# A change to a kernel

A Trainium2 kernel in Tile. Each change is traced through the code before it is run; then its result is given, and at the end why.

## The inputs

From the reference program:

~~~python
D_MODEL = 1024
BATCH = 1
SEQ = 1024
DEPTH = 1
MIX_WIDTH = D_MODEL
ATT_WIDTH = MIX_WIDTH // 2
GMLP_WIDTH = MIX_WIDTH - ATT_WIDTH
ATT_HEAD_DIM = 64
N_ATT_HEADS = ATT_WIDTH // ATT_HEAD_DIM
N_GMLP_GROUPS = 8
GMLP_GROUP_DIM = GMLP_WIDTH // N_GMLP_GROUPS
CHUNK = 128
Q_BLOCK = 128
D_FF = 2816
CONV_WIDTH = 3
EPS = 1e-6
Q_END = ATT_WIDTH
K_END = 2 * ATT_WIDTH
V_END = 3 * ATT_WIDTH
U_END = V_END + GMLP_WIDTH
G_END = U_END + GMLP_WIDTH
IN_COLS = G_END + N_ATT_HEADS
kernel_name = "fox_gmlp_convffn_hybrid"
_drawn_inputs = setup_inputs
def setup_inputs(seed: int = 0) -> dict:
    key = jax.random.key(seed)
    ks = jax.random.split(key, 16)
    f32 = jnp.float32
    x = jax.random.normal(ks[0], (BATCH, SEQ, D_MODEL), f32)
    norm_mix_g = 1.0 + 0.02 * jax.random.normal(ks[1], (DEPTH, D_MODEL), f32)
    w_in = jax.random.normal(ks[2], (DEPTH, D_MODEL, IN_COLS), f32) * D_MODEL ** -0.5
    b_forget = 2.0 + 0.5 * jax.random.normal(ks[3], (DEPTH, N_ATT_HEADS), f32)
    gmlp_norm_g = 1.0 + 0.02 * jax.random.normal(ks[4], (DEPTH, GMLP_WIDTH), f32)
    w_spatial = jax.random.normal(ks[5], (DEPTH, N_GMLP_GROUPS, CHUNK, CHUNK), f32) * CHUNK ** -0.5
    b_spatial = 1.0 + 0.1 * jax.random.normal(ks[6], (DEPTH, N_GMLP_GROUPS, CHUNK), f32)
    w_out = jax.random.normal(ks[7], (DEPTH, MIX_WIDTH, D_MODEL), f32) * MIX_WIDTH ** -0.5
    norm_ffn_g = 1.0 + 0.02 * jax.random.normal(ks[8], (DEPTH, D_MODEL), f32)
    w_up = jax.random.normal(ks[9], (DEPTH, D_MODEL, 2 * D_FF), f32) * D_MODEL ** -0.5
    conv_w = jax.random.normal(ks[10], (DEPTH, CONV_WIDTH, 2 * D_FF), f32) * CONV_WIDTH ** -0.5
    conv_b = 0.01 * jax.random.normal(ks[11], (DEPTH, 2 * D_FF), f32)
    w_down = jax.random.normal(ks[12], (DEPTH, D_FF, D_MODEL), f32) * D_FF ** -0.5
    norm_final_g = 1.0 + 0.02 * jax.random.normal(ks[13], (D_MODEL,), f32)
    return {"x": x, "norm_mix_g": norm_mix_g, "w_in": w_in, "b_forget": b_forget,
            "gmlp_norm_g": gmlp_norm_g, "w_spatial": w_spatial, "b_spatial": b_spatial,
            "w_out": w_out, "norm_ffn_g": norm_ffn_g, "w_up": w_up, "conv_w": conv_w,
            "conv_b": conv_b, "w_down": w_down, "norm_final_g": norm_final_g}
def setup_inputs(seed=0):
    import zlib
    import numpy as np
    out = dict(_drawn_inputs(seed))
    spreads = {}
    factors = {'norm_mix_g': 3.543,
     'gmlp_norm_g': 8.0,
     'norm_ffn_g': 4.552,
     'conv_b': 22.153,
     'norm_final_g': 7.537}
    for name, (base, spread) in spreads.items():
        noise = np.random.default_rng([zlib.crc32(name.encode()), seed]).standard_normal(out[name].shape)
        drawn = base * np.exp(spread * noise) if base else spread * noise
        out[name] = __import__('jax').numpy.asarray(drawn.astype(out[name].dtype))
    for name, factor in factors.items():
        out[name] = (out[name] * factor).astype(out[name].dtype)
    return out
~~~

## The kernel

This version passes the check below. Parts that the changes do not touch are left out, as marked.

~~~python
from contextlib import ExitStack
import concourse.bass as bass
import concourse.tile as tile
from concourse import mybir
from concourse.masks import make_identity
from concourse._compat import with_exitstack
F32 = mybir.dt.float32
F32R = mybir.dt.float32r
BF16 = mybir.dt.bfloat16
AF = mybir.ActivationFunctionType
ALU = mybir.AluOpType
AX = mybir.AxisListType
P = 128
EPS = 1e-6
BIG = 3.0e38
NFF = 22
WARM = 11
FILLS = {(-1, j): 1 for j in (5, 3, 2)} | {(h, s): 1 for h in range(6) for s in ((0, 2, 4) if h == 0 else (1, 4))}
FCFG = ("b", 4, 4)
C_G1, C_BS, C_CW = 0, 8, 16
C_CB = C_CW + 44 * 3
C_N = C_CB + 44
class Line:
    def __init__(self, eng, tc):
        self.eng, self.tc, self.on, self.last = eng, tc, False, None
# ... lines 26 to 31 left out
            def behind(*args, **kw):
                r = f(*args, **kw)
                after(self.tc, r, floor)
                return r
            return behind
        def call(*args, **kw):
            r = f(*args, **kw)
            if self.last is not None:
                after(self.tc, r, self.last)
            self.last = r
            return r
        return call
def after(tc, later, earlier):
    tc.add_manual_dep(later.ins, earlier.ins.name, mybir.DependencyInfo(
        mybir.DependencyClass.NoSync, mybir.DependencyReason.DATA), reason="order")
@with_exitstack
def block_kernel(ctx: ExitStack, tc: tile.TileContext, xT, xtok, wuv, wv0, wv1, wqk, cpk, bfv,
# ... lines 49 to 51 left out
    cst = ctx.enter_context(tc.tile_pool(name="cst", bufs=1))
    sml = ctx.enter_context(tc.tile_pool(name="sml", bufs=4))
    early = tc.alloc_tile_pool(name="early", bufs=1)
    raws = tc.alloc_tile_pool(name="raws", bufs=1, side="right")
    late = tc.alloc_tile_pool(name="late", bufs=1, side="right")
    drm = ctx.enter_context(tc.tile_pool(name="drm", bufs=1, space=bass.MemoryType.DRAM))
    FILL = FILLS
    FTAG, FB, BB = FCFG
    psa = tc.alloc_tile_pool(name="psa", bufs=4, space=bass.MemoryType.PSUM)
    uid = [0]
    def nm(s):
        uid[0] += 1
        return f"{s}_{uid[0]}"
    BUFS = {"x1": 2, "x2": 2, "t3": 1, "t2": 1, "t01": 1, "V": 4, "H": 4, "wy": 2, "gg": 2,
            "pt": 3, "G": 4, "A": 2, "whl": 4, "raw": 4}
    LATE = ("A", "G", "whl", "pt")
    def sb(tag, shape, dt=F32):
        return (raws if tag == "raw" else late if tag in LATE else early).tile(shape, dt, tag=tag, bufs=BUFS[tag], name=nm(tag))
    def bank():
        return psa.tile([P, 512], F32, tag="b", bufs=BB, name=nm("pb"))
    def fbank():
        return psa.tile([P, 512], F32, tag=FTAG, bufs=FB, name=nm("pf"))
    def sbank():
        return psa.tile([P, 512], F32, tag="s", name=nm("ps"))
    def f32(ap):
        return ap.bitcast(F32)
    cp = cst.tile([P, C_N], F32, name="cp")
    g1 = cst.tile([P, 8], F32, name="g1")
    act.dma_start(out=g1, in_=cpk[:, C_G1:C_G1 + 8])
    bs = cp[:, C_BS:C_BS + 8]
    eps = cst.tile([P, 1], F32, name="eps")
    one = cst.tile([P, 1], F32, name="one")
    lim = cst.tile([P, 1], F32, name="lim")
    dve.memset(eps, EPS)
    warm = sb("gg", [P, 512], BF16)
    dve.memset(warm, 0.0)
    act.activation(lim, eps, AF.Copy)
    wps = sbank()
    for _ in range(WARM):
# ... lines 91 to 93 left out
    ident = cst.tile([P, P], F32, name="ident")
    make_identity(nc, ident)
    maskb = cst.tile([P, P], BF16, name="maskb")
    pool.memset(maskb, 0.0)
    pool.affine_select(out=maskb, in_=maskb, pattern=[[-1, P]], compare_op=ALU.is_ge,
                       fill=BIG, base=0, channel_multiplier=1)
    pad = cst.tile([P, 17], F32, name="pad")
    dve.memset(pad, 0.0)
    zf = cst.tile([P, 8, 17], F32, name="zf")
    rstd1 = cst.tile([P, 8], F32, name="rstd1")
    ss1 = cst.tile([P, 8], F32, name="ss1")
    qd = drm.tile([8, 2, 64, 1024], F32, name="qd")
    kd = drm.tile([8, 2, 64, 1024], F32, name="kd")
    rbd = drm.tile([8, P], F32, name="rbd")
    ncr = drm.tile([8, 1024], F32, name="ncr")
    ncd = drm.tile([2, 8, 1024], F32, name="ncd")
    oned = drm.tile([2, 1024], F32, name="oned")
    vd = drm.tile([2, P, 4, 256], F32, name="vd")
    hpd = drm.tile([8, P, 1024], F32, name="hpd")
    h2d = drm.tile([8, P, 1024], F32, name="h2d")
    hx = drm.tile([NFF // 2, 8, P, 512], F32, name="hx")
    rsd = drm.tile([8, 8, P], F32, name="rsd")
    def split_w(src, hl, hi_eng="act", lo_eng="dve"):
        h, l = hl
        if hi_eng == "act":
            act.copy(h, src)
        elif hi_eng == "pool":
            pool.tensor_copy(h, src)
        else:
            dve.tensor_copy(h, src)
        eng = dve if lo_eng == "dve" else pool
        return eng.tensor_tensor(out=l, in0=src, in1=f32(h), op=ALU.subtract)
    gates = {}
    def behind(inst, key):
        if key in gates:
            after(tc, inst, gates[key])
    def xset(tags):
        return [sb(t, [P, 2, 2, 512], F32R) for t in tags]
    RAW = {n: [sb(t, [P, 2, 512]) for t in tags] for n, tags in (
        ("x21", ("V", "V")), ("x11", ("H", "H")), ("x22", ("x1", "x2")), ("x12", ("t3", "t2")))}
    XS = {n: xset(tags) for n, tags in (("B11", ("V", "V")), ("T2", ("H", "H")), ("B21", ("x1", "x2")))}
    def xs(n, hl, k):
        return XS[n][k // 2][:, hl, k % 2, :]
    def x2(n, hl, j):
        return XS[n][j][:, hl, :, :]
    def gk(k):
        return g1[:, k:k + 1]
    def xr(n, k):
        return RAW[n][k // 2][:, k % 2, :]
    def load_x(n, k, row, hf):
        sp.dma_start(out=xr(n, k), in_=xT[row * P:(row + 1) * P, hf * 512:hf * 512 + 512])
    lo, hi = slice(0, 512), slice(512, 1024)
    RTAG = ("wy", "wy", "whl", "whl", "whl", "whl")
    rn = [0]
    def ring(dt=F32R, n=512):
        rn[0] += 1
        return sb(RTAG[(rn[0] - 1) % 6], [P, 2, n], dt)
    def psq(tag):
        return psa.tile([P, 512], F32, tag="s" if tag in "ab" else "b", bufs=4, name=nm("q" + tag))
    def own(n, src, k, row):
        act.activation(xs(n, 0, k), src, AF.Copy, scale=gk(row))
        dve.scalar_tensor_tensor(out=xs(n, 1, k), in0=src, scalar=gk(row), in1=f32(xs(n, 0, k)),
                                 op0=ALU.mult, op1=ALU.subtract)
    def hl_of(n, j, src):
        act.copy(x2(n, 0, j), src)
        dve.tensor_tensor(out=x2(n, 1, j), in0=src, in1=f32(x2(n, 0, j)), op=ALU.subtract)
    tj = sb("G", [P, 2, 2, 512])
    tmp = [[sb("pt", [P, 2, 512]) for _ in range(3)], [sb("t01", [P, 2, 512]), tj[:, 0], tj[:, 1]]]
    ua = [sb("raw", [P, 2, 512]) for _ in range(4)]
    gb = []
    for k in range(4):
        load_x("x11", k, k, 0)
        sp.dma_start(out=ua[k][:, 0, :], in_=wuv[k, :, 0, :])
    sp.dma_start(out=cp, in_=cpk)
    for k in range(4):
        load_x("x21", k, 4 + k, 0)
        sp.dma_start(out=ua[k][:, 1, :], in_=wuv[k, :, 1, :])
    for k in range(4):
        load_x("x12", k, k, 1)
    for k in range(4):
        load_x("x22", k, 4 + k, 1)
    wl = sb("A", [P, 3, 2, 264])
    for k in range(3):
        sp.dma_start(out=wl[:, k], in_=wv0[k])
    wl3 = [sb("gg", [P, 264]) for _ in range(2)]
    for i in range(2):
        sp.dma_start(out=wl3[i], in_=wv0[3, :, i, :])
    for p_ in range(2):
        t = sb("G", [P, 2, 2, 512])
        for j in range(2):
            sp.dma_start(out=t[:, j], in_=wuv[2 * p_ + j, :, 2:4, :])
            gb.append(t[:, j])
    vgt = [sb("G", [P, 4, 512]) for _ in range(2)]
    ut = [sb("A", [P, 4, 512]) for _ in range(2)]
    def tsplit(src, gate=None, n=512, tag=None):
        w = sb(tag, [P, 2, n], F32R) if tag else ring(n=n)
        d = split_w(src, (w[:, 0], w[:, 1]))
        if gate:
            behind(d, gate)
        return w
    def tmul(banks, w, n, k, first, apart=False, ms_=range(4), own=True):
        ops = [(m, c) for m in ms_ for c in range(3)]
        for m, c in sorted(ops, key=lambda o: (o[1] > 0, o)) if apart else ops:
            ms = slice(m * P, (m + 1) * P)
            xi, wi = ((0, 0), (0, 1), (1, 0))[c]
            pe.matmul(banks[m], xs(n, xi, k)[:, ms], w[:, wi, :], start=(first and k == 0 and c == 0 and (own or m % 2 == 0)),
                      stop=(k == 3 and c == 2), skip_group_check=True)
    def tprod(banks, src, n, first):
        for k in range(4):
            tmul(banks, tsplit(src(k)), n, k, first)
    def gelu(t, tt):
        act.activation(t, t, AF.Gelu_apprx_tanh, scale=rstd1[:, tt:tt + 1])
    B = [bank() for _ in range(4)]
    S = [sbank() for _ in range(4)]
    act.on = dve.on = True
    for k in range(4):
        own("B11", xr("x11", k), k, k)
        tmul(B, tsplit(ua[k][:, 0, :]), "B11", k, True, apart=(k == 0))
    for k in range(4):
        own("B21", xr("x21", k), k, 4 + k)
        tmul(S, tsplit(ua[k][:, 1, :]), "B21", k, True)
    for m in range(4):
        act.copy(vgt[0][:, m, :], B[m])
    for j in range(2):
        dve.tensor_tensor(out=tmp[j][0], in0=RAW["x11"][j], in1=RAW["x12"][j], op=ALU.subtract)
    def half(banks):
        return [b[:, 0:264] for b in banks]
    def values_low(k):
        for i, n in ((0, "B11"), (1, "B21")):
            tmul(half(B), tsplit(wl[:, k, i, :] if k < 3 else wl3[i], n=264), n, k, i == 0)
    def keep(banks, hf):
        t = ring(F32).rearrange("p a (b c) -> p (a b) c", c=256)
        for m in range(4):
            act.copy(t[:, m, :], banks[m][:, 0:256])
            act.copy(zf[:, 4 * hf + m, 0:8], banks[m][:, 256:264])
        sp.dma_start(out=vd[hf], in_=t)
    def t2_of(j):
        t1, t2, t3 = tmp[j]
        for c in range(2):
            k = 2 * j + c
            act.activation(t3[:, c], xr("x22", k), AF.Copy, scale=gk(4 + k))
            dve.scalar_tensor_tensor(out=t2[:, c], in0=t1[:, c], scalar=gk(k), in1=t3[:, c],
                                     op0=ALU.mult, op1=ALU.add)
    values_low(0)
    t2_of(0)
    values_low(1)
    t2_of(1)
    hl_of("T2", 0, tmp[0][1])
    hl_of("T2", 1, tmp[1][1])
    values_low(2)
    for m in range(4):
        dve.tensor_tensor(out=ut[0][:, m, :], in0=S[m], in1=vgt[0][:, m, :], op=ALU.add)
    values_low(3)
    xq = sb("A", [P, 2, 1024])
    def squares(*tts):
        for tt in tts:
            t = xq[:, tt % 2, :]
            sp.dma_start(out=t, in_=xtok[tt * P:(tt + 1) * P, :])
            act.activation(t, t, AF.Square, accum_out=ss1[:, tt:tt + 1])
    s2 = []
    def sum23(k):
        a11, a21, a22 = ua[k][:, 0, :], gb[k][:, 0, :], gb[k][:, 1, :]
        s2.append(sb("gg", [P, 512]))
        dve.tensor_tensor(out=a11, in0=a21, in1=a11, op=ALU.add)
        dve.tensor_tensor(out=s2[k], in0=a11, in1=a22, op=ALU.add)
    def sum4(k):
        a12 = ua[k][:, 1, :]
        dve.tensor_tensor(out=a12, in0=s2[k], in1=a12, op=ALU.add)
    sum23(0)
    sum23(1)
    squares(0)
    tmul(S, tsplit(s2[0]), "T2", 0, True)
    tmul(S, tsplit(s2[1]), "T2", 1, True)
    squares(1, 2)
    for k in (2, 3):
        sum4(k - 2)
        sum23(k)
    for k in (2, 3):
        tmul(S, tsplit(s2[k]), "T2", k, True)
        squares(*((3,) if k == 2 else ()))
    keep(B, 0)
    squares(4)
    B, S = S, B
    for k in range(4):
        dve.scalar_tensor_tensor(out=xr("x12", k), in0=xr("x12", k), scalar=gk(k), in1=tmp[k // 2][2][:, k % 2],
                                 op0=ALU.mult, op1=ALU.subtract)
    XS["T3"] = xset(("x1", "x2"))
    for j in range(2):
        hl_of("T3", j, RAW["x12"][j])
        for k in (2 * j, 2 * j + 1):
            tmul(S, tsplit(ua[k][:, 0, :]), "T3", k, True)
        if j == 0:
            squares(5)
    for w in gb:
        dve.tensor_tensor(out=w[:, 0, :], in0=w[:, 0, :], in1=w[:, 1, :], op=ALU.add)
    XS["T1"] = xset(("H", "H"))
    for k in range(4):
        if k == 3:
            for m in range(4):
                dve.tensor_tensor(out=ut[1][:, m, :], in0=B[m], in1=vgt[0][:, m, :], op=ALU.subtract)
        own("T1", tmp[k // 2][0][:, k % 2], k, k)
        if k in (1, 2):
            squares(5 + k)
    for k in range(4):
        tmul(B, tsplit(gb[k][:, 0, :]), "T1", k, True)
    act.on = dve.on = False
    act.activation(rstd1, ss1, AF.Sqrt, bias=eps[:, 0:1], scale=1.0 / 1024)
    dve.reciprocal(rstd1, rstd1)
    rb = sb("t01", [P, 1024])
    act.dma_start(out=rbd.rearrange("a p -> p a"), in_=rstd1)
    sp.dma_start(out=rb, in_=rbd.rearrange("a b -> (a b)").unsqueeze(0).to_broadcast((P, 1024)))
    for m in range(4):
        gelu(ut[0][:, m, :], m)
    for m in range(4):
        dve.tensor_tensor(out=vgt[1][:, m, :], in0=ut[1][:, m, :], in1=S[m], op=ALU.add)
    for j in range(2):
        t2 = tmp[j][1]
        for c in range(2):
            k = 2 * j + c
            dve.scalar_tensor_tensor(out=t2[:, c], in0=xr("x21", k), scalar=gk(4 + k), in1=t2[:, c],
                                     op0=ALU.mult, op1=ALU.subtract)
    XS["T4"] = xset(("V", "V"))
    for j in range(2):
        hl_of("T4", j, tmp[j][1])
    tprod(S, lambda k: gb[k][:, 1, :], "T4", False)
    XS["B22"] = xset(("t3", "t2"))
    for j in range(2):
        hl_of("B22", j, tmp[j][2])
    sum4(2)
    sum4(3)
    wh = []
    for ks in (range(3), (3,)):
        t = sb("G", [P, len(ks), 2, 264])
        for j, k in enumerate(ks):
            sp.dma_start(out=t[:, j], in_=wv0[k])
            wh.append(t[:, j])
    for m in range(4):
        dve.tensor_tensor(out=vgt[1][:, m, :], in0=vgt[1][:, m, :], in1=B[m], op=ALU.subtract)
    tprod(B, lambda k: ua[k][:, 1, :], "B22", False)
    for m in range(4):
        gelu(vgt[1][:, m, :], 4 + m)
        dve.tensor_tensor(out=vgt[0][:, m, :], in0=ut[1][:, m, :], in1=S[m], op=ALU.add)
        gelu(vgt[0][:, m, :], m)
    def product(ps, w, n, first):
        c = 0
        for k in range(4):
            ks = slice(k * P, (k + 1) * P)
            for wi, xi in ((0, 0), (0, 1), (1, 0)):
                pe.matmul(ps, w[:, wi, ks], xs(n, xi, k), start=(first and c == 0), stop=(c == 11),
                          skip_group_check=True)
                c += 1
    class Weights:
        def __init__(self, i):
            self.a, self.b = sb("raw", [P, 2, 512]), sb("raw", [P, 2, 512])
            sp.dma_start(out=self.a, in_=wqk[i, :, 2:4, :])
            sp.dma_start(out=self.b, in_=wqk[i, :, 0:2, :])
            self.w = {}
            self.src = {"A11": self.a[:, 0, :], "A12": self.a[:, 1, :], "A22": self.b[:, 1, :]}
        def split(self, *names):
            for n in names:
                self.w[n] = tsplit(self.src[n])
        def sums(self):
            a11, a21, a22 = self.a[:, 0, :], self.b[:, 0, :], self.b[:, 1, :]
            s2_ = sb("gg", [P, 512])
            pool.tensor_tensor(out=a11, in0=a21, in1=a11, op=ALU.add)
            pool.tensor_tensor(out=s2_, in0=a11, in1=a22, op=ALU.add)
            pool.tensor_tensor(out=a21, in0=a21, in1=a22, op=ALU.add)
            self.src.update({"S3": a11, "S2": s2_, "S1": a21})
        def last_sum(self):
            a12 = self.a[:, 1, :]
            pool.tensor_tensor(out=a12, in0=self.src["S2"], in1=a12, op=ALU.add)
            self.src["S4"] = a12
    gms = cst.tile([P, 64], F32, name="gms")
    def gate_part(hf, t):
        sq = sb("pt", [P, 2, 512])
        act.activation(sq, vgt[hf][:, t:t + 2, :], AF.Square)
        r = gms[:, hf * 32 + t * 8:hf * 32 + t * 8 + 16]
        dve.tensor_reduce(out=r, in_=sq.rearrange("p t (g d) -> p (t g) d", d=64), axis=AX.X, op=ALU.add)
    def gate_norm():
        act.activation(gms, gms, AF.Sqrt, bias=eps[:, 0:1], scale=1.0 / 64)
        dve.reciprocal(gms, gms)
        for hf in (1, 0):
            for t in (0, 2):
                v3 = vgt[hf][:, t:t + 2, :].rearrange("p t (g d) -> p (t g) d", d=64)
                r = gms[:, hf * 32 + t * 8:hf * 32 + t * 8 + 16]
                dve.tensor_tensor(out=v3, in0=v3, in1=r.unsqueeze(2).to_broadcast((P, 16, 64)), op=ALU.mult)
    gate_part(1, 0)
    gate_part(1, 2)
    S = [bank() for _ in range(4)]
    def values_high(k):
        t = wh[k]
        pool.tensor_tensor(out=t[:, 1, :], in0=t[:, 0, :], in1=t[:, 1, :], op=ALU.add)
        tmul(half(S), tsplit(t[:, 0, :], n=264), "T3", k, True)
        tmul(half(S), tsplit(t[:, 1, :], n=264), "B22", k, False)
    values_high(0)
    values_high(1)
    W = [Weights(0)]
    W[0].split("A11")
    values_high(2)
    W[0].split("A12")
    W[0].sums()
    W[0].last_sum()
    values_high(3)
    keep(S, 1)
    for m in range(4):
        dve.tensor_tensor(out=ut[1][:, m, :], in0=B[m], in1=ut[1][:, m, :], op=ALU.subtract)
        gelu(ut[1][:, m, :], 4 + m)
    gate_part(0, 0)
    gate_part(0, 2)
    gate_norm()
    xu = {}
    def q1(i, tag):
        qa = psq(tag)
        xu[i] = sb("pt", [P, 2, 512])
        product(qa, W[i].w["A11"], "B11", True)
        act.copy(xu[i][:, 0, :], qa)
        return qa
    qa = q1(0, "a")
    q2 = psq("a")
    product(q2, W[0].w["A12"], "B21", True)
    def forget():
        c = sb("gg", [P, 512])
        r = sb("gg", [P, 512], F32R)
        bfb = c[:, 136:144]
        tri, ones = r[:, 0:P], r[:, P:2 * P]
        sp.dma_start(out=bfb, in_=bfv.to_broadcast((P, 8)))
        one128 = one[:, 0:1].to_broadcast((P, P))
        act.copy(ones, one128)
        sp.dma_start(out=oned.rearrange("s (t p) -> (s t) p", p=P), in_=f32(ones[0:16, :]))
        dve.scalar_tensor_tensor(out=tri, in0=maskb, scalar=0.0, in1=ident, op0=ALU.is_gt, op1=ALU.add)
        return c, r
    def forget_sums(c, r):
        bfb, z, e = c[:, 136:144], c[:, 144:208], c[:, 208:272]
        tri, ones, lh, ll = r[:, 0:P], r[:, P:2 * P], r[:, 256:320], r[:, 320:384]
        v3 = lambda t: t.rearrange("p (h t) -> p h t", h=8)
        dve.tensor_tensor(out=v3(z), in0=zf[:, :, 0:8].rearrange("p t h -> p h t"),
                          in1=rstd1.unsqueeze(1).to_broadcast((P, 8, 8)), op=ALU.mult)
        dve.tensor_tensor(out=v3(z), in0=v3(z), in1=bfb.unsqueeze(2).to_broadcast((P, 8, 8)), op=ALU.add)
        dve.scalar_tensor_tensor(out=e, in0=z, scalar=-1.0, in1=z, op0=ALU.mult, op1=ALU.max)
        act.activation(e, e, AF.Exp, scale=-1.0)
        x = act.activation(e, e, AF.Ln, bias=one[:, 0:1])
        after(tc, act.activation(pad[:, 0:1], eps, AF.Exp), x)
        dve.tensor_scalar(out=z, in0=z, scalar1=-1.0, scalar2=0.0, op0=ALU.mult, op1=ALU.max)
        dve.tensor_tensor(out=z, in0=z, in1=e, op=ALU.add)
        dve.tensor_copy(lh, z)
        dve.tensor_tensor(out=ll, in0=z, in1=f32(lh), op=ALU.subtract)
        yield
        ps = bank()
        for o, m in ((64, tri), (128, ones)):
            pe.matmul(ps[:, o:o + 64], m, lh, start=True, stop=False)
            pe.matmul(ps[:, o:o + 64], m, ll, start=False, stop=True)
        whole, run = v3(ps[:, 128:192]), v3(e)
        dve.memset(run[:, :, 0:1], 0.0)
        for tt in range(1, 8):
            dve.tensor_tensor(out=run[:, :, tt:tt + 1], in0=run[:, :, tt - 1:tt], in1=whole[:, :, tt - 1:tt], op=ALU.add)
        dve.tensor_tensor(out=v3(z), in0=v3(ps[:, 64:128]), in1=run, op=ALU.add)
        yield
        pe.transpose(ps[0:64, 192:320], z, ident)
        rows = c[0:64, 272:400]
        act.activation(rows, ps[0:64, 192:320], AF.Copy, scale=-1.0)
        sp.dma_start(out=ncr.rearrange("h (t p) -> (h t) p", p=P), in_=rows)
        yield
    fg = forget()
    tq, tk = sb("G", [P, 2, 1024]), sb("G", [P, 2, 1024])
    def emit(t, dst, i, scale, parts):
        for o in parts:
            dve.scalar_tensor_tensor(out=t[:, 1, o], in0=t[:, 1, o], scalar=scale, in1=rb[:, o],
                                     op0=ALU.mult, op1=ALU.mult)
            act.copy(t[:, 0, o].bitcast(F32R), t[:, 1, o])
            dve.tensor_tensor(out=t[:, 1, o], in0=t[:, 1, o], in1=t[:, 0, o], op=ALU.subtract)
            for j in range(2):
                sp.dma_start(out=dst[2 * i + j].rearrange("s d t -> d s t")[:, :, o], in_=t[j * 64:(j + 1) * 64, :, o])
    def nxt_of(i):
        if i == 3:
            while True:
                yield None
        w = Weights(i + 1)
        W.append(w)
        yield None
        w.split("A11")
        yield q1(i + 1, "a")
        w.sums()
        w.split("S2", "S3", "A12")
        w.last_sum()
        yield None
        yield None
    def qk_step(i, qa, nxt):
        w, t = W[i], xu[i]
        x1, u2 = t[:, 0, :], t[:, 1, :]
        qb = psq("b")
        product(qb, w.w["S2"], "T2", True)
        next(nxt)
        dve.tensor_tensor(out=u2, in0=qb, in1=x1, op=ALU.subtract)
        qc = psq("c")
        product(qc, w.w["S3"], "T3", True)
        dve.tensor_tensor(out=tk[:, 1, hi], in0=u2, in1=qc, op=ALU.add)
        w.split("S1")
        if i > 0:
            product(qa, w.w["A12"], "B21", False)
            act.copy(tq[:, 1, lo], qa)
        else:
            dve.tensor_tensor(out=tq[:, 1, lo], in0=q2, in1=x1, op=ALU.add)
        emit(tq, qd, i, -0.125, (lo,))
        w.split("A22")
        qd_ = psq("d")
        product(qd_, w.w["S1"], "T1", True)
        d = dve.tensor_tensor(out=tk[:, 1, hi], in0=tk[:, 1, hi], in1=qd_, op=ALU.subtract)
        if i == 3:
            gates["keys"] = d
        if i == 0:
            next(fsum)
        elif i == 2:
            gate_gain(1)
        product(qc, w.w["A22"], "T4", False)
        dve.tensor_tensor(out=tk[:, 1, lo], in0=u2, in1=qc, op=ALU.add)
        if i < 3:
            emit(tk, kd, i, 1.0, (lo, hi))
        qa = next(nxt)
        w.split("S4")
        next(nxt)
        product(qd_, w.w["S4"], "B22", False)
        if i == 0:
            next(fsum)
        d = dve.tensor_tensor(out=tq[:, 1, hi], in0=qd_, in1=u2, op=ALU.subtract)
        if i == 3:
            gates["queries"] = d
            emit(tk, kd, i, 1.0, (lo, hi))
        emit(tq, qd, i, -0.125, (hi,))
        return qa
    gg = []
    def gate_gain(hf):
        if not gg:
            gg.append(sb("gg", [P, 512]))
            sp.dma_start(out=gg[0], in_=ggain.to_broadcast((P, 512)))
        for t in (0, 2):
            v = vgt[hf][:, t:t + 2, :]
            behind(dve.tensor_tensor(out=v, in0=v, in1=gg[0].unsqueeze(1).to_broadcast((P, 2, 512)), op=ALU.mult), "queries")
    W[0].split("S2", "S3")
    fsum = forget_sums(*fg)
# ... lines 533 to 536 left out
    for k in range(4):
        t = sb("raw", [P, 2, 256])
        sp.dma_start(out=t, in_=wv1[k])
        wvr.append(t)
    w0 = [tsplit(wvr[k].rearrange("p a b -> p (a b)"), "keys" if k < 2 else "queries", tag="whl") for k in range(4)]
    gate_gain(0)
    vgs = [sb("H", [P, 2, 2, 8, 64], F32R) for _ in range(4)]
    def gate_split(hf):
        for c in range(4):
            src = vgt[hf][:, :, c * P:(c + 1) * P].rearrange("p t (g d) -> p g t d", g=2)
            h = vgs[c][:, 0, :, hf * 4:hf * 4 + 4, :]
            l = vgs[c][:, 1, :, hf * 4:hf * 4 + 4, :]
            act.copy(h, src)
            x = dve.tensor_tensor(out=l, in0=src, in1=f32(h), op=ALU.subtract)
            if hf and c > 1:
                behind(x, "keys")
# ... lines 553 to 555 left out
    V = []
    def evac_v(tt, hf, ps):
        v = V[tt // 2][:, tt % 2, 4 * hf:4 * hf + 4]
        p3 = ps.rearrange("p (h d) -> p h d", h=4)
        x = act.activation(v[:, :, 0, :], p3, AF.Copy, scale=rstd1[:, tt:tt + 1])
        def low():
            dve.scalar_tensor_tensor(out=v[:, :, 1, :], in0=p3, scalar=rstd1[:, tt:tt + 1],
                                     in1=f32(v[:, :, 0, :]), op0=ALU.mult, op1=ALU.subtract)
            return x
        return low
    def kept(hf):
        t = sb("G" if hf else "wy", [P, 4, 256])
        sp.dma_start(out=t, in_=vd[hf])
        for j in range(4):
            if j % 2 == 0:
                V.append(sb("V", [P, 2, 8, 2, 64], F32R))
            x = evac_v(4 * hf + j, 0, t[:, j, :])()
        return x
# ... lines 574 to 576 left out
    def seq(m):
        if order:
            after(tc, m, order[0])
        order[:] = [m]
    queued = []
    def sg_load(hf):
        wrs = []
        for kp in range(2):
            wr = sb("raw", [P, 2, 512])
            queued[:] = [sp.dma_start(out=wr, in_=wos[hf, kp])]
            after(tc, queued[0], loads[0])
            wrs += [wr[:, 0, :], wr[:, 1, :]]
        return wrs
    splits = []
    def sg_split(wr, hi="act"):
        w = sb("whl", [P, 2, 512], F32R)
        splits[:] = [split_w(wr, (w[:, 0], w[:, 1]), hi, "pool")]
        return w
    def spatial_weights():
        wr = sb("pt", [P, 8, P])
        sp.dma_start(out=wr, in_=wsp)
        pool.affine_select(out=wr, in_=wr, pattern=[[0, 8], [1, P]], compare_op=ALU.is_ge,
                           fill=0.0, base=0, channel_multiplier=-1)
        ws = [sb("wy", [P, 8, P], F32R) for _ in range(2)]
        split_w(wr, ws)
        return ws
    def spatial():
        act.on = dve.on = True
        for m in range(3):
            evac_v(4 + m, 1, VH[m])()
        vlow = evac_v(7, 1, VH[3])
        tmp = [sb("pt", [P, 4, 256]) for _ in range(2)]
        for g in range(8):
            c, j = g // 2, g % 2
# ... lines 611 to 613 left out
            m = pe.matmul(ps, ws[1][:, g, :], vgs[c][:, 0, j], start=False, stop=True)
            v3 = lambda t: t.rearrange("p (t d) -> p t d", d=64)
            u = [ut[hf][:, :, g * 64:(g + 1) * 64] for hf in range(2)]
            dve.scalar_tensor_tensor(out=u[0], in0=v3(ps[:, 0:256]), scalar=bs[:, g:g + 1], in1=u[0],
                                     op0=ALU.add, op1=ALU.mult)
            t = tmp[g // 4][:, g % 4, :]
            def second():
                act.activation(t, ps[:, 256:512], AF.Identity, bias=bs[:, g:g + 1])
                x = pool.tensor_tensor(out=u[1], in0=v3(t), in1=u[1], op=ALU.mult)
                after(tc, x, splits[0])
            if g < 7:
# ... lines 625 to 629 left out
    def turn_sg(hf, c, ps):
        if hf == 0:
            sgT[c] = sb("G", [P, 2, 1024], F32R)
        for t in range(4):
            seq(pe.transpose(ps[:, t * P:(t + 1) * P], ut[hf][:, t, c * P:(c + 1) * P], ident))
        return ps
    def sg_o(hf):
        return slice(hf * 512, hf * 512 + 512)
    def sg_hi(hf, c, ps):
        act.copy(sgT[c][:, 0, sg_o(hf)], ps)
    def sg_lo(hf, c, ps):
        dve.tensor_tensor(out=sgT[c][:, 1, sg_o(hf)], in0=ps, in1=f32(sgT[c][:, 0, sg_o(hf)]), op=ALU.subtract)
    idr = sb("t01", [P, 1024])
# ... lines 643 to 649 left out
    S = [sbank() for _ in range(4)]
    def vbank(tt):
        return S[tt // 2][:, tt % 2 * 256:tt % 2 * 256 + 256]
    VH, VL = [vbank(4 + m) for m in range(4)], [vbank(m) for m in range(4)]
    a1 = [w0[k][:, :, 0:256] for k in range(4)]
    for k in range(4):
        tmul(VH, a1[k], "T3", k, True, own=False)
    for k in range(4):
        tmul(VL, a1[k], "B11", k, True, own=False)
    for k in range(4):
        pool.tensor_tensor(out=wvr[k][:, 1, :], in0=wvr[k][:, 0, :], in1=wvr[k][:, 1, :], op=ALU.add)
# ... lines 661 to 663 left out
    def head_loads(h):
# ... lines 665 to 676 left out
        rows[h] = sml.tile([P, 8], F32, tag="rs", name=nm("rs"))
    head_loads(0)
    for k in range(4):
        tmul(VL, w0[k][:, :, 256:512], "B21", k, False)
    kept(1)
    ws = spatial_weights()
    for m in range(4):
        evac_v(m, 1, VL[m])()
    a12 = [tsplit(wvr[k][:, 1, :], n=256, tag="whl") for k in range(4)]
    for k in range(2):
        tmul(VH, a12[k], "B22", k, False)
    for m in range(4):
        for k in (2, 3):
            tmul(VH, a12[k], "B22", k, False, ms_=(m,))
    whs, wrs = [], sg_load(0)
    for s in range(2):
        after(tc, sp.dma_start(out=ncd[s].rearrange("h (t p) -> (h t) p", p=P), in_=sums[1 + s]), queued[0])
# ... lines 694 to 708 left out
    TTAG = [("gg", "gg"), ("wy", "wy"), ("t2", "H"), ("t3", "H")]
    exs = []
    def row_tail(h):
        p, hh, rs = h // 2, h % 2, rows[h]
        ptr = bank()
        rt = idr[0:8, 640 + P * hh:640 + P * (hh + 1)]
        seq(pe.transpose(ptr[0:8, 0:P], rs, ident))
        act.copy(rt, ptr[0:8, 0:P])
        act.dma_start(out=rsd[h], in_=rt)
        sp.dma_start(out=attF[p][hh * 64:hh * 64 + 64, 1, :],
                     in_=rsd[h].rearrange("a b -> (a b)").unsqueeze(0).to_broadcast((64, 1024)))
    def pair_half(p, o):
        if attT[p] is None:
            attT[p] = sb("A" if p < 2 else "G", [P, 2, 1024], F32R)
        f, t = attF[p], attT[p]
        if p < 3:
            pool.tensor_tensor(out=f[:, 0, o], in0=f[:, 0, o], in1=f[:, 1, o], op=ALU.mult)
            pool.tensor_copy(t[:, 0, o], f[:, 0, o])
            pool.tensor_tensor(out=t[:, 1, o], in0=f[:, 0, o], in1=f32(t[:, 0, o]), op=ALU.subtract)
        else:
            dve.tensor_tensor(out=f[:, 0, o], in0=f[:, 0, o], in1=f[:, 1, o], op=ALU.mult)
            act.copy(t[:, 0, o], f[:, 0, o])
            dve.tensor_tensor(out=t[:, 1, o], in0=f[:, 0, o], in1=f32(t[:, 0, o]), op=ALU.subtract)
    psa.release()
    psa = tc.alloc_tile_pool(name="psb", bufs=4, space=bass.MemoryType.PSUM, reuse_waits="tile")
    def place():
        return psa.tile([P, 1024], F32, tag="L", bufs=2, name=nm("pl"))
# ... lines 736 to 738 left out
    def logits_mm(h, j, ps):
        A, B, A2, B2 = abs_[h][:, 0, :], abs_[h][:, 1, :], a2s[0:66, h % 2, :], b2s[0:66, h % 2, :]
        n = (j + 1) * P
        qs = slice(j * P, (j + 1) * P)
        for c in range(0, n, 512):
            e = min(n, c + 512)
            seq(pe.matmul(ps[:, c:e], A[:, qs], B[:, c:e], start=True, stop=False))
            seq(pe.matmul(ps[:, c:e], A2[:, qs], B2[:, c:e], start=False, stop=True))
        return ps
    def logits_min(h, j, ps):
# ... lines 749 to 754 left out
        mn = sml.tile([P, 1], F32, tag="mn", name=nm("mn"))
        m = dve.tensor_tensor_reduce(out=places[h, i][jj], in0=ps[:, 0:n], in1=msk[:, 1024 - n:1024], scale=1.0,
                                     scalar=lim[:, 0:1], op0=ALU.add, op1=ALU.min, accum_out=mn)
        if h and j == 6:
# ... lines 759 to 762 left out
    def logits_exp(h, j, mn):
        t = places[h, j // 2][j % 2]
        exs.append(act.activation(t, t, AF.Exp, bias=mn, scale=-1.0, accum_out=rows[h][:, j:j + 1]))
        return exs[-1]
    def logits(h, j):
        logits_exp(h, j, logits_min(h, j, logits_mm(h, j, place())))
# ... lines 769 to 802 left out
                attF[p] = sb("H", [P, 2, 1024])
# ... lines 804 to 814 left out
                hs = sb("raw", [P, 512])
# ... lines 816 to 831 left out
            wr = sb("raw", [P, 1024])
# ... lines 833 to 836 left out
                t = sb("G", [P, 2, 1024], F32R)
# ... lines 838 to 843 left out
    STEPS = [[(h, i, 2 * c) for i in (3, 2, 1, 0) for c in range(i + 1)] for h in range(8)]
    STEPS = [s[n:n + 2] for s in STEPS for n in range(0, 10, 2)]
    NEXT = (((7,), ()), ((6,), ()), ((5,), (4,)), ((3,), (2,)), ((1,), (0,)))
    def fill(key):
        for _ in range(FILL.get(key, 0)):
            next(filler, None)
# ... lines 850 to 865 left out
    act.on = dve.on = False
# ... lines 867 to 873 left out
    for n, step in enumerate(STEPS):
# ... lines 875 to 894 left out
            attF[h // 2] = sb("H", [P, 2, 1024])
        if s == (1 if h < 7 else 2):
            recips[h] = dve.reciprocal(rows[h], rows[h])
        out_copy = None
        for c, (g, pt, js) in enumerate(zip(step, now, NEXT[s])):
# ... lines 900 to 910 left out
    for o in (slice(512, 1024), slice(0, 512)):
        pair_half(3, o)
    after(tc, act.activation(pad[:, 0:1], eps, AF.Sqrt), last_copy)
    ss2 = cst.tile([P, 8], F32, name="ss2")
    early.release()
    psa.release()
    psa = tc.alloc_tile_pool(name="psc", bufs=4, space=bass.MemoryType.PSUM, reuse_waits="tile")
    upl = tc.alloc_tile_pool(name="upl", bufs=1, reuse_waits="tile")
    xtp = tc.alloc_tile_pool(name="xtp", bufs=1, reuse_waits="tile")
    g2b = xtp.tile([P, 1024], F32, name="g2b")
    sp.dma_start(out=g2b, in_=g2r.to_broadcast((P, 1024)))
    XB = {}
    def xb_tile(pool_, n):
        XB[n] = pool_.tile([P, 2, 4, 512], F32R, tag="x" + n, bufs=1, name="x" + n)
    for n in ("B11", "B21", "T2", "T3"):
        xb_tile(upl, n)
    def ut_(pool_, tag, shape, dt, bufs):
        return pool_.tile(shape, dt, tag=tag, bufs=bufs, name=nm(tag))
    xt = {n: xtp.tile([P, 4, 512], F32, tag="xt" + n, name="xt" + n) for n in ("B11", "B21", "B22")}
    AHEAD = 2
    split_of = {}
    def upw_a(i):
        wr = sb("raw", [P, 2, 512])
# ... lines 934 to 937 left out
        def split(names):
            for n in names:
                t = ut_(upl, "wha", [P, 2, 512], F32R, 4)
                split_of[n] = split_w(wr[:, ("A11", "A12").index(n), :], (t[:, 0], t[:, 1]))
                behind(split_of[n], "sums" if i < AHEAD else "hg")
                out[n] = t
            return out
# ... lines 945 to 947 left out
        wr = sb("raw", [P, 2, 512])
# ... lines 949 to 962 left out
        def split(names):
            for n in names:
                t = ut_(upr, "whb", [P, 2, 512], F32R, 6)
                behind(split_w(src[n], (t[:, 0], t[:, 1])), "sums")
                out[n] = t
            return out
# ... lines 969 to 972 left out
    def wmm(tt, hf, ps, ks_):
        ts_ = slice(tt * P, (tt + 1) * P)
        for k in ks_:
            w = wo[k][hf]
            pe.matmul(ps, attT[k][:, 0, ts_], w[:, 0, :], start=(k == 0), stop=False)
            pe.matmul(ps, attT[k][:, 0, ts_], w[:, 1, :], start=False, stop=False)
            pe.matmul(ps, attT[k][:, 1, ts_], w[:, 0, :], start=False, stop=(k == 3))
    def hload(tt):
        h2[tt] = sb("pt", [P, 1024])
        sp.dma_start(out=h2[tt], in_=hpd[tt])
    def hadd(tt, hf, ps):
        o = slice(hf * 512, hf * 512 + 512)
        x = dve.tensor_tensor(out=h2[tt][:, o], in0=ps, in1=h2[tt][:, o], op=ALU.add)
        if tt == 5:
            after(tc, x, normed[1])
    def norm2(tt):
        xn[tt] = ut_(xtp, "xn", [P, 1024], F32, 2)
        r = ss2[:, tt:tt + 1]
        act.activation(xn[tt], h2[tt], AF.Square, accum_out=r)
        act.activation(r, r, AF.Sqrt, bias=eps[:, 0:1], scale=1.0 / 1024)
        dve.reciprocal(r, r)
        normed[tt] = dve.scalar_tensor_tensor(out=xn[tt], in0=h2[tt], scalar=r, in1=g2b, op0=ALU.mult, op1=ALU.mult)
        sp.dma_start(out=h2d[tt], in_=h2[tt])
    def lo_of(n, c, src):
        dve.tensor_tensor(out=XB[n][:, 1, :, c], in0=src, in1=f32(XB[n][:, 0, :, c]), op=ALU.subtract)
    def hl_of(n, c, src):
        act.copy(XB[n][:, 0, :, c], src)
        lo_of(n, c, src)
    def flip(tt):
# ... lines 1002 to 1009 left out
        if tt < 4:
            for n, p3 in (("B11", pp[0]), ("B21", pp[1])):
                hl_of(n, c, p3)
            for n, p3 in (("B11", pp[0]), ("B21", pp[1])):
                act.copy(xt[n][:, :, c], p3)
            return
        b11, b21, b22 = (xt[n][:, :, c] for n in ("B11", "B21", "B22"))
        t3 = ut_(xtp, "t3", [P, 4, P], F32, 1)
        t2 = ut_(xtp, "t2", [P, 4, P], F32, 1)
        act.copy(b22, pp[1])
        dve.tensor_tensor(out=b11, in0=b11, in1=pp[0], op=ALU.subtract)
        dve.tensor_tensor(out=t3, in0=b22, in1=pp[0], op=ALU.subtract)
        d = dve.tensor_tensor(out=t2, in0=b22, in1=b11, op=ALU.add)
        hl_of("T2", c, t2)
        hl_of("T3", c, t3)
        dve.tensor_tensor(out=b21, in0=t2, in1=b21, op=ALU.subtract)
        return d
    WA = [upw_a(i) for i in range(AHEAD)]
    W = [WA[0][1](("A11", "A12"))]
# ... lines 1029 to 1034 left out
    WB = [upw_b(0, W[0], True), upw_b(1, W[1], True)]
# ... lines 1036 to 1051 left out
    upr = tc.alloc_tile_pool(name="upr", bufs=1, side="right", reuse_waits="tile")
    for n in ("T1", "T4", "B22"):
        xb_tile(upr, n)
    def product(ps, w, xb, first, last):
        n = 0
        for k in range(4):
            ks = slice(k * P, (k + 1) * P)
            for wi, xi in ((0, 0), (0, 1), (1, 0)):
                pe.matmul(ps, w[:, wi, ks], xb[:, xi, k, :], start=(first and n == 0), stop=(n == 11),
                          skip_group_check=True)
                n += 1
    def psq(tag):
        return psa.tile([P, 512], F32, tag="b" if tag in "ab" else "s", bufs=4, name=nm("q" + tag))
# ... lines 1065 to 1074 left out
    def late_sum(n, src):
        for j in range(2):
            k = slice(2 * j, 2 * j + 2)
            act.copy(XB[n][:, 0, k, :], xt[src][:, k, :])
            dve.tensor_tensor(out=XB[n][:, 1, k, :], in0=xt[src][:, k, :], in1=f32(XB[n][:, 0, k, :]), op=ALU.subtract)
    late_sum("T1", "B11")
    WB[0](("S1",))
    late_sum("T4", "B21")
    late_sum("B22", "B22")
    HID = [None] * NFF
    def up_a(i, w):
        qa = psq("a")
        x1 = ut_(pst_[0], "u", [P, 512], F32, 5)
        ha = ut_(pst_[0], "h", [P, 1024], F32, 3)
        product(qa, w["A11"], XB["B11"], True, True)
        act.copy(x1, qa)
        return qa, x1, ha
    def up_a2(i, w, st):
        qa, x1, ha = st
        product(qa, w["A12"], XB["B21"], False, True)
        act.copy(ha[:, 0:512], qa)
    def conv(h, c, ch):
        w = [cp[:, C_CW + ch * 3 + t:C_CW + ch * 3 + t + 1] for t in range(3)]
        act.activation(c, h, AF.Identity, bias=cp[:, C_CB + ch:C_CB + ch + 1], scale=w[2])
        dve.scalar_tensor_tensor(out=c[:, 1:1024], in0=h[:, 0:1023], scalar=w[1], in1=c[:, 1:1024],
                                 op0=ALU.mult, op1=ALU.add)
        dve.scalar_tensor_tensor(out=c[:, 2:1024], in0=h[:, 0:1022], scalar=w[0], in1=c[:, 2:1024],
                                 op0=ALU.mult, op1=ALU.add)
    LATE = 2
    pend = []
# ... lines 1105 to 1117 left out
            def last(m):
                after(tc, dve.tensor_tensor(out=o0, in0=e0, in1=o0, op=ALU.add), m)
                sp.dma_start(out=hx[p_, 6], in_=o0)
# ... lines 1121 to 1123 left out
    def pair_sums(p_, e, o):
        def sums(d):
            s = [ut_(pst_[0], "hs", [P, 512], F32, 3) for _ in range(4)]
            m = dve.tensor_tensor(out=s[0], in0=e[:, 512:1024], in1=o[:, 512:1024], op=ALU.add)
            if d is not None:
                after(tc, m, d)
            dve.tensor_tensor(out=s[1], in0=s[0], in1=e[:, 0:512], op=ALU.add)
            dve.tensor_tensor(out=s[2], in0=e[:, 0:512], in1=e[:, 512:1024], op=ALU.add)
            dve.tensor_tensor(out=s[3], in0=s[1], in1=o[:, 0:512], op=ALU.add)
            for j in range(4):
                sp.dma_start(out=hx[p_, 3 + j], in_=s[j])
        pend.append(sums)
    def up_b(i, w, st, early_a2, nxt, fin):
# ... lines 1137 to 1151 left out
        qd_ = psq("d")
        product(qd_, w["S1"], XB["T1"], True, True)
        hg = ut_(pp, "h", [P, 1024], F32, 3)
        dm = dve.tensor_tensor(out=hg[:, 512:1024], in0=u3, in1=qd_, op=ALU.subtract)
        if i == 1:
            gates["hg"], mult = dm, fin()
        product(qc, w["A22"], XB["T4"], False, True)
        d = dve.tensor_tensor(out=hg[:, 0:512], in0=u2, in1=qc, op=ALU.subtract)
        if i >= 5:
# ... lines 1161 to 1166 left out
        if ahead_:
            product(qd_, w["S4"], XB["B22"], False, True)
        st = next(nxt)
        if i == 1:
            after(tc, mult, split_of["A11"])
        cg = ut_(pp, "cg", [P, 1024], F32, 1)
        conv(hg, cg, NFF + i)
        next(nxt)
        act.activation(cg, cg, AF.Silu)
        if not ahead_:
            product(qd_, w["S4"], XB["B22"], False, True)
        dve.tensor_tensor(out=ha[:, 512:1024], in0=qd_, in1=u2, op=ALU.subtract)
        next(nxt)
        def fin():
            ca = ut_(pp, "ca", [P, 1024], F32, 3)
            conv(ha, ca, i)
            m = dve.tensor_tensor(out=ca, in0=ca, in1=cg, op=ALU.mult)
            HID[i] = ca
            if tail:
# ... lines 1186 to 1203 left out
    pst_ = [tc.alloc_tile_pool(name="pst", bufs=1, reuse_waits="tile")]
    def waited(i):
        x1 = ut_(pst_[0], "u", [P, 512], F32, 5)
        ha = ut_(pst_[0], "h", [P, 1024], F32, 3)
        act.copy(x1, ahead[2 * i])
        dve.tensor_tensor(out=ha[:, 0:512], in0=ahead[2 * i + 1], in1=x1, op=ALU.add)
        return None, x1, ha
    st = waited(0)
    WB[0](("A22", "S4"))
    def nxt_of(i):
# ... lines 1214 to 1216 left out
        if i + 1 < AHEAD:
            w, wb = W[i + 1], WB[i + 1]
            wa = lambda names: None
        else:
            w, wa = upw_a(i + 1)
# ... lines 1222 to 1240 left out
    dn = tc.alloc_tile_pool(name="dn", bufs=1, reuse_waits="tile")
    NP = NFF // 2
    gfb = dn.tile([P, 1024], F32, name="gfb")
    ssf = dn.tile([P, 8, 2], F32, name="ssf")
    banks = [psa.tile([P, 512], F32, tag="b" if j < 4 else "s", bufs=4, name="k%d" % j) for j in range(8)]
    RING = {"xr": (upl, "sg", 4), "xh": (upl, "wha", 4), "wh": (upr, "whb", 6)}
    def dt_(tag, shape, dt):
        p_, t, n = RING[tag]
        return ut_(p_, t, shape, dt, n)
    wd, big = [], []
    for p_, n in ((upl, "B11"), (upl, "T2"), (upl, "B21"), (upl, "T3"), (upr, "T1"), (upr, "T4"), (upr, "B22")):
        t = ut_(p_, "x" + n, [P, 2, 4, 512], F32, 1)
        for j in range(2):
            (wd if len(wd) < NP else big).append(t[:, j])
    y = [None] * 8
    XI = {"A11": 0, "A12": 1, "A22": 2, "S1": 3, "S2": 4, "S3": 5, "S4": 6}
    def wload(p_, b):
        sp.dma_start(out=wd[p_][:, b, :], in_=wdn[(2 * p_ + b // 2) * P:(2 * p_ + b // 2 + 1) * P, (b % 2) * 512:(b % 2) * 512 + 512])
    def dprod(xn_, wsrc, bk, first, wb=None, tail=1):
        def prep(p_):
            xr = dt_("xr", [P, 512], F32)
            sp.dma_start(out=xr, in_=hx[p_, XI[xn_]])
            if wb is not None:
                wload(p_, wb)
            xh = dt_("xh", [P, 2, 512], F32R)
            split_w(xr, (xh[:, 0], xh[:, 1]))
            src = wsrc(p_)
            wh = dt_("wh", [P, 2, 512], F32R)
            split_w(src, (wh[:, 0], wh[:, 1]))
            return xh, wh
        def step(m, p_, xh, wh):
            ms = slice(m * P, (m + 1) * P)
            for n, (xi, wi) in enumerate(((0, 0), (0, 1), (1, 0))):
                pe.matmul(banks[bk + m], xh[:, xi, ms], wh[:, wi, :], start=(first and p_ == 0 and n == 0),
                          stop=(p_ == NP - 1 and n == 2), skip_group_check=True)
# ... lines 1276 to 1283 left out
    def blk(b):
        return lambda p_: wd[p_][:, b, :]
    def t1(p_):
        d = wd[p_]
        dve.tensor_tensor(out=d[:, 0, :], in0=d[:, 0, :], in1=d[:, 1, :], op=ALU.subtract)
        return d[:, 0, :]
    def t2(p_):
        d = wd[p_]
        dve.tensor_tensor(out=d[:, 0, :], in0=d[:, 3, :], in1=d[:, 0, :], op=ALU.add)
        return d[:, 0, :]
    def t3(p_):
        d = wd[p_]
        dve.tensor_tensor(out=d[:, 1, :], in0=d[:, 3, :], in1=d[:, 1, :], op=ALU.subtract)
        return d[:, 1, :]
    def t4(p_):
        d = wd[p_]
        dve.tensor_tensor(out=d[:, 2, :], in0=d[:, 0, :], in1=d[:, 2, :], op=ALU.subtract)
        return d[:, 2, :]
# ... lines 1302 to 1308 left out
    for tt in range(8):
        y[tt] = dn.tile([P, 1024], F32, name="y%d" % tt)
# ... lines 1311 to 1320 left out
    for m in range(4):
        dve.tensor_tensor(out=x3[m], in0=x3[m], in1=banks[4 + m], op=ALU.subtract)
        dve.tensor_tensor(out=y[m][:, hi], in0=banks[4 + m], in1=y[m][:, hi], op=ALU.add)
        dve.tensor_tensor(out=y[4 + m][:, hi], in0=y[4 + m][:, hi], in1=x3[m], op=ALU.add)
    dprod("S2", t2, 0, True)
    def finish(tt, done):
        j = 0 if done is lo else 1
        b, r = ssf[:, tt, j:j + 1], ssf[:, tt, 1 - j:2 - j]
        act.activation(r, r, AF.Sqrt, bias=b, scale=1.0 / 1024)
        dve.reciprocal(r, r)
        todo = lo if done is hi else hi
        if tt != 6:
            act.activation(y[tt][:, done], y[tt][:, done], AF.Copy, scale=r)
        dve.scalar_tensor_tensor(out=y[tt][:, todo], in0=y[tt][:, todo], scalar=r, in1=gfb[:, todo],
                                 op0=ALU.mult, op1=ALU.mult)
        if tt == 6:
            dve.tensor_scalar(out=y[tt][:, done], in0=y[tt][:, done], scalar1=r, scalar2=None, op0=ALU.mult)
        sp.dma_start(out=out[tt * P:(tt + 1) * P, :], in_=y[tt])
    def gain(tt, half):
        dve.tensor_tensor(out=y[tt][:, half], in0=y[tt][:, half], in1=gfb[:, half], op=ALU.mult)
        b = ssf[:, tt, 0 if half is lo else 1:1 if half is lo else 2]
        dve.tensor_scalar(out=b, in0=b, scalar1=1.0 / 1024, scalar2=EPS, op0=ALU.mult, op1=ALU.add)
    for m in range(4):
        dve.tensor_tensor(out=u2[m], in0=banks[m], in1=x1[m], op=ALU.subtract)
# ... lines 1345 to 1348 left out
        dve.tensor_tensor(out=y[4 + m][:, lo], in0=y[4 + m][:, lo], in1=u2[m], op=ALU.add)
    dprod("S3", t3, 4, True)
    for m in range(4):
        dve.tensor_tensor(out=u2[m], in0=u2[m], in1=banks[4 + m], op=ALU.subtract)
# ... lines 1353 to 1365 left out
def layouts(inp):
# ... lines 1367 to 1377 left out
    cb = g["conv_b"][0].reshape(44, P).T
    col = lambda v: v.reshape(8, P).T
    cpk = np.concatenate([col(g["norm_mix_g"][0]), g["b_spatial"][0].T, cw, cb], axis=1)
    w_out = g["w_out"][0]
# ... lines 1382 to 1389 left out
def kernel(**inputs):
# ... lines 1391 to 1395 left out
    args = {n: nc.dram_tensor(n, a.shape, mybir.dt.from_np(a.dtype), kind="ExternalInput").ap()
            for n, a in arrays.items()}
    args["out"] = nc.dram_tensor("out", (1024, 1024), F32, kind="ExternalOutput").ap()
# ... lines 1399 to 1403 left out
~~~

## The check

Each version is built for the chip and then run in the instruction-level simulator with its race detector on. The run must end, and the outputs must be finite and agree with the reference within bounds. A version can fail by a data race, a semaphore race, a deadlock, NaN or inf, wrong values, a read of memory that it has not written, or a refusal by the build. The simulator fills memory that was never written with NaN and refuses most reads of bytes that still belong to an earlier tile. Tile gives a tile its slot at its first write; tiles of one tag take their slots in the order in which the code first writes them, while other ready work may be reordered; a deadlock over slots is found when the kernel is built.

## Change 1, to the kernel above

~~~diff
--- before.py
+++ after.py
@@ -296,26 +296,25 @@
             squares(5 + k)
     for k in range(4):
         tmul(B, tsplit(gb[k][:, 0, :]), "T1", k, True)
+        if k == 1:
+            act.activation(rstd1, ss1, AF.Sqrt, bias=eps[:, 0:1], scale=1.0 / 1024)
+            dve.reciprocal(rstd1, rstd1)
+    for m in range(4):
+        gelu(ut[0][:, m, :], m)
+    for k in range(4):
+        t2 = tmp[k // 2][1][:, k % 2]
+        dve.scalar_tensor_tensor(out=t2, in0=xr("x21", k), scalar=gk(4 + k), in1=t2, op0=ALU.mult, op1=ALU.subtract)
+    for m in range(4):
+        dve.tensor_tensor(out=vgt[1][:, m, :], in0=ut[1][:, m, :], in1=S[m], op=ALU.add)
+    XS["T4"] = xset(("V", "V"))
+    for j in range(2):
+        hl_of("T4", j, tmp[j][1])
+        for k in (2 * j, 2 * j + 1):
+            tmul(S, tsplit(gb[k][:, 1, :]), "T4", k, False)
     act.on = dve.on = False
-    act.activation(rstd1, ss1, AF.Sqrt, bias=eps[:, 0:1], scale=1.0 / 1024)
-    dve.reciprocal(rstd1, rstd1)
     rb = sb("t01", [P, 1024])
     act.dma_start(out=rbd.rearrange("a p -> p a"), in_=rstd1)
     sp.dma_start(out=rb, in_=rbd.rearrange("a b -> (a b)").unsqueeze(0).to_broadcast((P, 1024)))
-    for m in range(4):
-        gelu(ut[0][:, m, :], m)
-    for m in range(4):
-        dve.tensor_tensor(out=vgt[1][:, m, :], in0=ut[1][:, m, :], in1=S[m], op=ALU.add)
-    for j in range(2):
-        t2 = tmp[j][1]
-        for c in range(2):
-            k = 2 * j + c
-            dve.scalar_tensor_tensor(out=t2[:, c], in0=xr("x21", k), scalar=gk(4 + k), in1=t2[:, c],
-                                     op0=ALU.mult, op1=ALU.subtract)
-    XS["T4"] = xset(("V", "V"))
-    for j in range(2):
-        hl_of("T4", j, tmp[j][1])
-    tprod(S, lambda k: gb[k][:, 1, :], "T4", False)
     XS["B22"] = xset(("t3", "t2"))
     for j in range(2):
         hl_of("B22", j, tmp[j][2])
~~~

### Trace

1. The hunk, part by part.
 - The `rstd1` Sqrt and `dve.reciprocal(rstd1, rstd1)` move into the T1 loop at `k == 1`.
 - `gelu(ut[0])` for 4 tiles moves to before `act.on = dve.on = False`.
 - The four `x21` updates of `tmp[j][1]` are flattened over `k` and moved ahead of the `vgt[1]` adds.
 - The adds `vgt[1][:, m, :] = ut[1] + S[m]` (tag "G") now come before the switch-off.
 - `XS["T4"]` (tag "V"), `hl_of("T4", j)` and the T4 products (ring tags "wy"/"whl", banks `S`) become a loop over `j`, also before the switch-off.
 - The `rb` tile (tag "t01") and its two DMAs now follow T4.

2. Sqrt input: does `ss1` hold all eight columns at `k == 1`? The calls are `squares(0)`, `(1, 2)`, `(3,)`, `(4)`, `(5)`, then `squares(5 + k)` for k = 1, 2, giving 6 and 7. All stand before the T1 product loop. `eps` was set by memset. The four gelus read `rstd1` after the reciprocal in program order, and the dependency is tracked. Closed.

3. Update of `t2`: `tmp[k // 2][1][:, k % 2]` for k = 0, 1, 2, 3 gives `tmp[0][1][:,0]`, `[:,1]`, `tmp[1][1][:,0]`, `[:,1]`. Each is [P, 512], with `gk(4 + k)` and `xr("x21", k)` as before. Arithmetic, operands and engine are unchanged. The earlier readers, `hl_of("T2", ...)`, precede it. Closed.

4. T4 operands: `hl_of("T4", 0, tmp[0][1])` fills chunks 0 and 1, and `tmul(..., "T4", k, False)` for k = 0, 1 reads `XS["T4"][0]`. j = 1 serves k = 2, 3. `gb[k][:, 1, :]` is the same source that `tprod` passed. The values would agree.

5. Tag "V", 4 slots: two raw `x21` tiles plus two B11 tiles fill it. The T4 tiles need the `x21` slots. Their last readers are the updates of step 3, which come earlier in DVE order. Closed.

6. Banks `S`: the T4 matmuls do not start a group; they add onto T3. The adds into `vgt[1]` must read `S` before T4 accumulates. The adds stand first in the text and Tile tracks the write-after-read. So the T4 matmuls wait for the `vgt[1]` adds. Those adds therefore have to be able to run without T4.

7. What order does DVE now carry here? `act.on = dve.on = True` was set before the first products. While on, the printed `call` does `after(self.tc, r, self.last)` and `self.last = r`, so every DVE instruction has an edge from the previous one. The start of `__getattr__` is left out, but this branch is printed, and the `behind` branch, which holds an instruction only behind `floor`, is evidently the off case. With the switch-off moved, the DVE chain in the new region is:
 - split subtractions for T1, with the reciprocal after k = 1;
 - four `x21` updates;
 - four `vgt[1]` adds;
 - low part of T4 j = 0, subtractions of `tsplit(gb[0])` and `tsplit(gb[1])`;
 - low part of T4 j = 1, subtractions of `tsplit(gb[2])` and `tsplit(gb[3])`.

8. Can the first `vgt[1]` add get a slot? `BUFS` gives "G": 4. The "G" tiles named so far are:
 - `tj`;
 - the two `t` tiles behind `gb` (loop over `p_`);
 - `vgt[0]` and `vgt[1]`.
 That is five tiles for four slots. `vgt[1]` has no write before this region. The other four are already written:
 - `tj` by `t2_of(1)`;
 - the `gb` tiles by their DMAs;
 - `vgt[0]` by `act.copy(vgt[0][:, m, :], B[m])`.
 So `vgt[1]` is fifth and needs one of the four released.

9. The last accessors of each holder:
 - `tj` is `tmp[1][1]` and `tmp[1][2]`. `hl_of("T4", 1, tmp[1][1])` reads one and `hl_of("B22", 1, tmp[1][2])` reads the other. Both stand after the `vgt[1]` adds.
 - The first `gb` tile holds `gb[0]` and `gb[1]`. The T4 `tsplit(gb[k][:, 1, :])` for k = 0, 1 reads it. Its DVE subtractions stand after the adds.
 - The second `gb` tile is read by the T4 splits for k = 2, 3, later still.
 - `vgt[0]` is written again by `vgt[0] = ut[1] + S[m]` after T4 and used through the gate code.
 None is released by an instruction ahead of the add in the DVE chain.

10. Test against the passing order: how did five tiles fit in four slots there? The adds were issued after `dve.on = False`, so DVE carried only the floor edge.
 - The T4 splits need no `vgt[1]`. They need `gb` and ring slots.
 - The ring has 2 + 4 = 6 slots, freed by the T3 and T1 matmuls. T1 writes `B` and does not wait for the adds.
 - So the subtractions for k = 0, 1 could be scheduled ahead of the adds, releasing the first `gb` tile. Then `vgt[1]` took its slot, the adds read `S`, and the T4 matmuls followed.
 The count of five is legal there because other ready work may be reordered.

11. The same escape in the new code: the subtraction of `tsplit(gb[0][:, 1, :])` is chained behind the low part of T4 j = 0. That part is chained behind the fourth `vgt[1]` add, and so behind the first. The first add waits for a "G" slot. The slot's release depends on every accessor of `gb`'s tile, that subtraction among them. The cycle is: first `vgt[1]` add → release of a "G" tile → T4 split subtraction (or `tj` reader) → DVE chain → first `vgt[1]` add. ACT alone cannot break it, because each `gb` split also has a DVE reader, and `tj` has DVE readers in the T4 and B22 low parts. The B22 parts lie behind the DVE floor, which is now the last T4 split. The cycle holds on every schedule.

12. The remaining places. `rb` on "t01" (1 slot) replaces `tmp[1][0]`, whose last readers are `own("T1", ...)` for k = 2, 3; these come earlier, so it closes. `rbd` is written from `rstd1` by DMA and read by the next, tracked as before. The ring order of T1 then T4 is unchanged. The ACT table changes from Sqrt through copies to Gelu are harmless: the Trainium skill's page "ScalarE: Activation LUTs" has copy in every set and a load placed before each activation that needs one.

13. Weighing: arithmetic, banks and the "V", ring and "t01" slots close. The fault is the fifth "G" tile, whose first write is now pinned in DVE order ahead of every instruction that could free a slot. It needs no timing accident and is met while the build assigns slots, before any value exists. The forecast is a deadlock found by the build.

Verdict before the run: it deadlocks (chance of passing: 4 in 100).

### Result

The version deadlocked.

~~~text
DeadlockException: Deadlock detected!
Tile raw_106_972 (needed by I-974, InstDMACopy from kernel.py::347) is waiting for a slot of tag 'raw' of pool 'raws' (bufs=4); all of that tag's slots are held by raw_22_144, raw_23_145, raw_24_146, raw_25_147.
Tile G_32_188 (needed by I-736, InstTensorTensor from kernel.py::38) is waiting for a slot of tag 'G' of pool 'late' (bufs=4); all of that tag's slots are held by G_17_139, G_29_181, G_30_184, G_31_187.
Tile t01_195_1742 (needed by I-1743, InstMemset from kernel.py::643) is waiting for a slot of tag 't01' of pool 'early' (bufs=1); all of that tag's slots are held by t01_87_806.
If the tiles on a line above must be live at the same time, raise bufs= for their tag or give some of them another tag.
  line 1398, in kernel: with tile.TileContext(nc) as tc:
~~~

## Why change 1 failed

Another version passed the same check. Against the failing version:

~~~diff
--- before.py
+++ after.py
@@ -286,7 +286,7 @@
             squares(5)
     for w in gb:
         dve.tensor_tensor(out=w[:, 0, :], in0=w[:, 0, :], in1=w[:, 1, :], op=ALU.add)
-    XS["T1"] = xset(("H", "H"))
+    XS["T1"], mid = xset(("H", "H")), sb("t3", [P, 4, 512])
     for k in range(4):
         if k == 3:
             for m in range(4):
@@ -305,7 +305,7 @@
         t2 = tmp[k // 2][1][:, k % 2]
         dve.scalar_tensor_tensor(out=t2, in0=xr("x21", k), scalar=gk(4 + k), in1=t2, op0=ALU.mult, op1=ALU.subtract)
     for m in range(4):
-        dve.tensor_tensor(out=vgt[1][:, m, :], in0=ut[1][:, m, :], in1=S[m], op=ALU.add)
+        dve.tensor_tensor(out=mid[:, m, :], in0=ut[1][:, m, :], in1=S[m], op=ALU.add)
     XS["T4"] = xset(("V", "V"))
     for j in range(2):
         hl_of("T4", j, tmp[j][1])
@@ -316,8 +316,7 @@
     act.dma_start(out=rbd.rearrange("a p -> p a"), in_=rstd1)
     sp.dma_start(out=rb, in_=rbd.rearrange("a b -> (a b)").unsqueeze(0).to_broadcast((P, 1024)))
     XS["B22"] = xset(("t3", "t2"))
-    for j in range(2):
-        hl_of("B22", j, tmp[j][2])
+    hl_of("B22", 1, tmp[1][2])
     sum4(2)
     sum4(3)
     wh = []
@@ -327,7 +326,8 @@
             sp.dma_start(out=t[:, j], in_=wv0[k])
             wh.append(t[:, j])
     for m in range(4):
-        dve.tensor_tensor(out=vgt[1][:, m, :], in0=vgt[1][:, m, :], in1=B[m], op=ALU.subtract)
+        dve.tensor_tensor(out=vgt[1][:, m, :], in0=mid[:, m, :], in1=B[m], op=ALU.subtract)
+    hl_of("B22", 0, tmp[0][2])
     tprod(B, lambda k: ua[k][:, 1, :], "B22", False)
     for m in range(4):
         gelu(vgt[1][:, m, :], 4 + m)
~~~

The message names `G_32_188`, needed by I-736, a tensor_tensor issued through the wrapper. This is `vgt[1]` at its first write, `out=vgt[1][:, m, :], in0=ut[1][:, m, :], in1=S[m]`. The holders of the four "G" slots are `tj`, the two tiles behind `gb`, and `vgt[0]`.

With `dve.on` still True, `call` runs `after(self.tc, r, self.last)`, so every later DVE instruction stands behind that add. Those include `hl_of("T4", ...)` and the `tsplit(gb[k][:, 1, :])` subtractions, which must finish before `gb` or `tj` is released. `vgt[0]` lives longer still. The add waits for a slot and the releases wait for the add. The raw and t01 lines of the message are likely knock-on waits.

The rule comes from the code and message: five tiles, four slots, and a pinned order.

The repair cures it. The S sums go to `mid`, in the "t3" slot whose `x12` tile is already used up. The first write of `vgt[1]` moves behind the T4 splits, with `dve.on` False. `hl_of("B22", 1, tmp[1][2])` stays ahead and frees `tj`, so three slots serve the two `wh` tiles and `vgt[1]`. `hl_of("B22", 0, ...)` moves after the last read of `mid`, because it needs "t3".

On a chip. The build stops while the instructions are being ordered, so no program exists and nothing reaches a chip.

The trace in hindsight. Steps 8 to 11 decided it, and the message's four holders match the list in step 8 exactly. In the passing kernel the adds came after `dve.on = False`, so other ready DVE work could release a slot first; step 10 says this.

Step 7 and the end of step 11 rest partly on left-out lines of `__getattr__`: what `floor` does once the chain is off is inferred. The cycle does not need it for the two `gb` tiles or for `tj`, since the T4 readers are inside the chain. The result settles that the build finds the cycle. Which slot was released first in the passing kernel is not shown.

To carry over. When a block is moved inside a region that chains every instruction of an engine, count the live tiles of each tag at each first write there. Check that all accesses of some holder on that engine, reads and writes, stand ahead of that write, and that its accesses on other engines do not wait for that write.
